# A change to a kernel

A Trainium2 kernel in raw Bass. Each change is traced through the code before it is run; then its result is given, and at the end why.

## The inputs

From the reference program:

~~~python
D_MODEL = 2048
BATCH = 1
SEQ = 256
DEPTH = 2
N_MEM = 256
HEAD_DIM = 128
N_MEM_HEADS = 4
MEM_W = N_MEM_HEADS * HEAD_DIM
MIX_W = D_MODEL - MEM_W
DN_HEADS = MIX_W // HEAD_DIM
DN_CHUNK = 64
CONV_W = 5
GM_GROUPS = MIX_W // HEAD_DIM
GM_CHUNK = 128
FFN_HIDDEN = 4 * D_MODEL
N_MIXERS = 2
N_DN_LAYERS = (DEPTH + 1) // 2
N_GM_LAYERS = DEPTH // 2
DN_IN = 4 * MIX_W + 4 * DN_HEADS + MEM_W
GM_IN = 2 * MIX_W + MEM_W
RMS_EPS = 1e-6
L2_EPS = 1e-6
kernel_name = "bidir_hybrid_deltanet_gmlp_memxattn"
_drawn_inputs = setup_inputs
def setup_inputs(seed: int = 0) -> dict:
    key = jax.random.key(seed)
    ks = jax.random.split(key, 24)
    f32 = jnp.float32
    nrm = lambda k, shape, scale: jax.random.normal(k, shape, f32) * scale
    gain = lambda k, shape: 1.0 + 0.05 * jax.random.normal(k, shape, f32)
    dt = jnp.exp(jax.random.uniform(ks[5], (N_DN_LAYERS, 2, DN_HEADS), f32)
                 * (np.log(0.1) - np.log(0.001)) + np.log(0.001))
    return {
        "x": nrm(ks[0], (BATCH, SEQ, D_MODEL), 1.0),
        "mem": nrm(ks[1], (BATCH, N_MEM, D_MODEL), 1.0),
        "mem_norm_g": gain(ks[2], (D_MODEL,)),
        "tok_norm_g": gain(ks[3], (DEPTH, D_MODEL)),
        "dn_w_in": nrm(ks[4], (N_DN_LAYERS, D_MODEL, DN_IN), D_MODEL ** -0.5),
        "dn_conv_w": nrm(ks[6], (N_DN_LAYERS, CONV_W, 3 * MIX_W), CONV_W ** -0.5),
        "dn_a_log": jnp.log(jax.random.uniform(ks[7], (N_DN_LAYERS, 2, DN_HEADS), f32, 1.0, 16.0)),
        "dn_dt_bias": dt + jnp.log(-jnp.expm1(-dt)),
        "dn_out_norm_g": gain(ks[8], (N_DN_LAYERS, HEAD_DIM)),
        "gm_w_in": nrm(ks[9], (N_GM_LAYERS, D_MODEL, GM_IN), D_MODEL ** -0.5),
        "gm_v_norm_g": gain(ks[10], (N_GM_LAYERS, MIX_W)),
        "gm_w_s": nrm(ks[11], (N_GM_LAYERS, GM_GROUPS, GM_CHUNK, GM_CHUNK), 0.5 * GM_CHUNK ** -0.5),
        "gm_b_s": gain(ks[12], (N_GM_LAYERS, GM_GROUPS, GM_CHUNK)),
        "mem_w_kv": nrm(ks[13], (DEPTH, D_MODEL, 2 * MEM_W), D_MODEL ** -0.5),
        "tok_w_out": nrm(ks[14], (DEPTH, MIX_W + MEM_W, D_MODEL), (MIX_W + MEM_W) ** -0.5),
        "ffn_norm_g": gain(ks[15], (DEPTH, D_MODEL)),
        "ffn_w1": nrm(ks[16], (DEPTH, D_MODEL, FFN_HIDDEN), D_MODEL ** -0.5),
        "ffn_w2": nrm(ks[17], (DEPTH, FFN_HIDDEN, D_MODEL), FFN_HIDDEN ** -0.5),
        "final_norm_g": gain(ks[18], (D_MODEL,)),
    }
def setup_inputs(seed=0):
    import zlib
    import numpy as np
    out = dict(_drawn_inputs(seed))
    spreads = {}
    factors = {'mem_norm_g': 8.0, 'gm_v_norm_g': 21.964, 'gm_b_s': 11.13, 'dn_out_norm_g': 3.748}
    for name, (base, spread) in spreads.items():
        noise = np.random.default_rng([zlib.crc32(name.encode()), seed]).standard_normal(out[name].shape)
        drawn = base * np.exp(spread * noise) if base else spread * noise
        out[name] = __import__('jax').numpy.asarray(drawn.astype(out[name].dtype))
    for name, factor in factors.items():
        out[name] = (out[name] * factor).astype(out[name].dtype)
    return out
~~~

## The kernel

This version passes the check below. Parts that the changes do not touch are left out, as marked.

~~~python
from contextlib import ExitStack
from itertools import chain
import numpy as np
import concourse.bass as bass
from concourse import mybir
F32 = mybir.dt.float32
F32R = mybir.dt.float32r
ACT = mybir.ActivationFunctionType
ALU = mybir.AluOpType
AX = mybir.AxisListType
P = 128
D = 2048
SEQ = 256
HD = 128
NH = 12
MIX = NH * HD
CONV = 5
HID = 8192
NB = 512
KT = D // P
SLABS = 8
# ... lines 22 to 24 left out
LEVELS = (2, 4, 8, 16, 32, 64)
# ... lines 26 to 49 left out
R_KV, R_QM, R_DN = 0, 2, 3
R_OUT = (19, 58)
# ... lines 52 to 58 stand in the diff
PART_A = (0, 1, 6, 7, 2, 3)
PART_B = (4, 5)
A_SMALL, A_MEMN, A_KT, A_XN, A_GATE, A_ATT0, A_DN = 0, 2, 10, 14, 22, 25, 37
DA, DD, DE, DF, DG, DH, DI = 0, 6, 10, 14, 18, 22, 26
DV = DI + 12
DFT = DI + 6 * len(LEVELS) + 2
DWV = DFT + 4
# ... lines 66 to 74 stand in the diff
A_WS = A_TN1 + 8
# ... lines 76 to 80 left out
assert DN_AUX % 4 == 0
# ... lines 82 to 93 stand in the diff
                  dn_out_norm_g, gm_w_in, gm_v_norm_g, gm_w_s, gm_b_s, mem_w_kv, tok_w_out, ffn_norm_g,
# ... lines 95 to 97 left out
    def sem(name):
        if name not in sem_of:
            sem_of[name] = ctx.enter_context(nc.semaphore(name))
        return sem_of[name]
    def sb(stack, name, shape, dt=F32):
        return stack.enter_context(nc.sbuf_tensor(name, shape, dt))
    with ctx:
        cst = sb(ctx, "cst", [P, C_ALL])
        dn = ExitStack()
        r1 = sb(dn, "r1", [P, 6192])
        tok = sb(dn, "tok", [P, 3, 2, NB])
# ... lines 109 to 121 left out
        before = ExitStack()
# ... lines 123 to 150 left out
        xT_hi, xT_lo = xT[:, :, 0], xT[:, :, 1]
# ... lines 152 to 157 left out
        mix = sb(ctx, "mix", [P, 2, MIX])
# ... lines 159 to 172 left out
        aux = [ctx.enter_context(nc.psum_tensor(f"aux{i}", [P, NB], F32)) for i in range(4)]
# ... lines 174 to 177 left out
        proj = projections[:, 0:3 * 2 * NB].rearrange("p (x m c) -> p x m c", x=3, m=2)
# ... lines 179 to 184 left out
        NT = r1[:, 0:2048].rearrange("p (d m h i) -> p d m h i", d=2, m=2, h=4)
# ... lines 186 to 190 left out
        S = state_out[:, 0].rearrange("p d (h i) -> p d h i", h=4)
# ... lines 192 to 206 left out
        moT = [memKT[:, layer] for layer in range(2)]
# ... lines 208 to 220 left out
        tile_used = sem("tile_used")
        result_drained = [sem("result_drained0"), sem("result_drained1")]
        aux_filled = [sem(f"aux_filled{i}") for i in range(4)]
# ... lines 224 to 230 stand in the diff
        def up_bank(R, j, f):
            return aux[f] if j else banks[(2 * (R % 2) + f) % 4]
        def filled(e, n, rounds=0):
            e.wait_ge(aux_filled[n % 4], rounds + (n // 4 + 1))
        def drained(e, n, rounds=0):
            e.wait_ge(aux_drained[n % 4], rounds + (n // 4 + 2))
        def may_fill(e, n, rounds=0):
            e.wait_ge(aux_drained[n % 4], rounds + (n // 4 + 1))
        def result(e, B):
            e.wait_ge(tile_used, B * 16 + 16)
        def norm_known(e, r):
            e.wait_ge(sem("rstd_ready"), 2 * r + 2)
        def slab_done(e, t):
            e.wait_ge(tile_used, 2 * t + 2)
# ... lines 245 to 247 left out
        def freed(ins, n):
            return ins.then_inc(aux_drained[n % 4], 1)
        def free_result(ins, m):
            return ins.then_inc(result_drained[m], 1)
        def beside(stages, steps, alone=()):
            n = 0
            for _ in steps:
                next(stages, None)
                n += 1
                while n in alone:
                    next(stages, None)
                    n += 1
            finish(stages)
# ... lines 261 to 265 left out
        def _(sp):
            def load(w, k0, n0, B, s):
                for kt in (2 * s, 2 * s + 1):
                    if isinstance(k0, int):
                        rows = w[k0 + kt * P:k0 + (kt + 1) * P]
                    else:
                        rows = w[bass.ds(k0 + kt * P, P)]
                    if not (isinstance(B, int) and 16 * B + kt < SLOTS):
                        sp.wait_ge(tile_used, B * 16 + (kt + 1 - SLOTS))
                    sp.dma_start(raw[:, kt % SLOTS], rows[:, bass.ds(n0, NB)]).then_inc(landed[kt % SLOTS], 16)
# ... lines 276 to 302 left out
            for half in range(2):
                cols = slice(half * (D // 2), (half + 1) * (D // 2))
                sp.dma_start(mem_tok[:, :, cols], mem_rows[:, :, cols]).then_inc(sem(f"mem_loaded{half}"), 16)
# ... lines 306 to 308 left out
            def load_x(half, name):
                cols = slice(half * (D // 2), (half + 1) * (D // 2))
                sp.dma_start(h[:, :, cols], x_rows[:, :, cols]).then_inc(sem(name), 16)
# ... lines 312 to 319 left out
            sp.dma_start(wg, dn_w_in[0][:, 4 * MIX:4 * MIX + 48].rearrange("(k p) n -> p k n", p=P)
# ... lines 321 to 336 stand in the diff
                for s in range(SLABS):
                    for kt in (2 * s, 2 * s + 1):
                        sp.wait_ge(tile_used, g * 80 + (16 * (B_DN1 + 3) + kt + 1 - SLOTS))
                        sp.dma_start(raw[:, kt % SLOTS],
                                     mem_w_kv[1][bass.ds(g * (D // 2) + kt % 8 * P, P), (1 - s // 4) * NB:(2 - s // 4) * NB]
# ... lines 342 to 350 stand in the diff
                    for p in part:
                        for k in range(2):
                            slot = (2 * t + k) % SLOTS
                            sp.wait_ge(tile_used, 2 * t + k + 1 - SLOTS)
# ... lines 355 to 361 left out
            sp.dma_start(ws[:], gm_w_s[0].rearrange("g i j -> i g j")).then_inc(sem("ws_loaded"), 16)
            sp.dma_start(vgain[:], gm_v_norm_g[0:1].broadcast_to([P, MIX])).then_inc(sem("vgain_loaded"), 16)
# ... lines 364 to 367 left out
            sp.wait_ge(sem("attention_split"), 2)
# ... lines 369 to 378 left out
        def _(pe):
            def slab(B, s, R, parity, kt0, act_hi, act_lo, first, last):
                for k in range(2):
                    kt = kt0 + k
                    slot = (2 * s + k) % SLOTS
                    pe.wait_ge(tiles_split, B * 16 + (2 * s + k + 1))
                    start = first and k == 0
                    for m in range(2):
                        if start:
                            pe.wait_ge(result_drained[m], R + 1)
                        acc = banks[2 * parity + m][:]
                        tokens = slice(m * P, (m + 1) * P)
                        pe.matmul(acc, act_hi[:, kt, tokens], w_hi[:, slot], start=start, stop=False)
                        pe.matmul(acc, act_hi[:, kt, tokens], w_lo[:, slot], start=False, stop=False)
                        mm = pe.matmul(acc, act_lo[:, kt, tokens], w_hi[:, slot], start=False,
                                       stop=last and k == 1)
                    mm.then_inc(tile_used, 1)
# ... lines 396 to 426 left out
            def transposes(n, pieces, rounds=0):
                may_fill(pe, n, rounds)
                for col, src in pieces:
                    w = src.shape[0]
                    t = pe.transpose(aux[n % 4][0:src.shape[1], col:col + w], src, cst[0:w, C_ID:C_ID + w])
                t.then_inc(aux_filled[n % 4], 1)
            def pair_transposes(n, src, p, rounds=0):
                transposes(n, [((k * 2 + m) * P, src[:, m, (2 * p + k) * P:(2 * p + k + 1) * P])
                               for k in range(2) for m in range(2)], rounds)
            def block_steps(B, R, fill=None):
                for s in range(SLABS):
                    if fill is not None:
                        drained(pe, fill[s])
                    slab(B, s, R, R % 2, 2 * s, xT_hi, xT_lo, s == 0, s == SLABS - 1)
                    yield
            def refill(fill, src, plan, R=None):
                for pairs in plan:
                    for p in pairs:
                        if R is not None:
                            for m in range(2):
                                pe.wait_ge(result_drained[m], R + p // 2 + 3)
                        pair_transposes(fill[p], src, p)
                    yield
            def keys():
                for m in range(2):
                    pe.wait_ge(result_drained[m], R_KV + 3)
                for hh in range(4):
                    transposes(A_KT + hh, [(m * P, ktok[:, 0, m, hh * P:(hh + 1) * P]) for m in range(2)])
# ... lines 455 to 461 stand in the diff
                for pairs in REFILL[1:]:
                    for p in pairs:
# ... lines 464 to 483 left out
            def gates():
# ... lines 485 to 487 left out
                for kt in range(KT):
                    mm = pe.matmul(aux[n % 4][0:96, :], wg_both[:, kt], xT[:, kt], start=kt == 0, stop=kt == KT - 1)
# ... lines 490 to 508 left out
            def attention(layer, n0, R):
# ... lines 510 to 515 left out
                for m in range(2):
                    for hp in range(2):
# ... lines 518 to 520 left out
                        for k in range(2):
                            mm = pe.matmul(aux[n % 4][:, k * 256:(k + 1) * 256], qT[:, 2 * hp + k, m * P:(m + 1) * P],
# ... lines 523 to 531 left out
                for hp in range(2):
                    n = n0 + 10 + hp
                    drained(pe, n0 + 6 + 2 * hp)
                    drained(pe, n0 + 7 + 2 * hp)
                    may_fill(pe, n)
                    for k in range(2):
                        for mt in range(2):
                            mm = pe.matmul(aux[n % 4][:, k * 256:(k + 1) * 256],
                                           memV[:, layer, mt, (2 * hp + k) * P:(2 * hp + k + 1) * P],
                                           probT[:, mt, 2 * hp + k, :], start=mt == 0, stop=mt == 1)
# ... lines 542 to 551 stand in the diff
                        mm = pe.matmul(bank(n)[part, i * width:(i + 1) * width], lhs(i), rhs(i), start=True, stop=True)
                    done(mm, n)
# ... lines 554 to 572 stand in the diff
                yield
                for _ in range(1 * roomy):
                    yield
                for X in range(2):
# ... lines 577 to 584 stand in the diff
                    done(pe.matmul(bank(DF + f)[:], ones, g_up[:, f].rearrange("p h i -> p (h i)"),
                                   start=True, stop=True), DF + f)
# ... lines 587 to 589 left out
                for m in range(2):
                    for hp in range(2):
                        n = DG + 2 * m + hp
                        fill(n)
                        for k in range(2):
                            hh = 2 * hp + k
                            mm = pe.matmul(bank(n)[:, k * 256:(k + 1) * 256], kqT[:, 1, hh, m * P:(m + 1) * P],
# ... lines 597 to 600 left out
                for d in range(2):
# ... lines 602 to 608 stand in the diff
                    yield
                two_of = lambda t, d, c: t[:, d, 2 * c:2 * c + 2, :].rearrange("p x j -> p (x j)")
                for l, s in enumerate(LEVELS):
                    even = lambda c, d: XL[:, d, c // 2, 2 * (c % 2):2 * (c % 2) + 2, :].rearrange(
                        "p h (b two s) -> p h b two s", two=2, s=s)[:, :, :, 0, :]
                    for d in range(2):
# ... lines 615 to 619 left out
                                pe.wait_ge(sem("x0_pool"), g * 4 + 4)
                        else:
                            have(level_aux(l - 1, d, "XY"))
# ... lines 623 to 629 stand in the diff
                        have(level_aux(l, d, "Y"))
                        have(level_aux(l, d, "XT"))
# ... lines 632 to 634 left out
                    yield
# ... lines 636 to 642 stand in the diff
                for n in range(4):
                    have(DFT + n)
# ... lines 645 to 673 left out
                for _ in range(3 * roomy):
# ... lines 675 to 682 stand in the diff
            def late_stream(g):
                for c in range(5):
# ... lines 685 to 696 stand in the diff
            with pe.Fori(0, 2) as g:
                beside(deltanet(g, A_DN, g * (DN_AUX // 4), True), late_stream(g))
            late_keys()
            def projection_part(part, t, R):
                for n in range(4):
                    for j, p in enumerate(part):
                        if p < 6:
                            drained(pe, mix_fill[0][p])
                        else:
                            pe.wait_ge(sem("attention_split"), 1)
# ... lines 707 to 725 stand in the diff
            def ffn(layer, next_steps, next_fill=None):
                for half in range(2):
# ... lines 728 to 734 left out
                    if half == 0:
                        for n in range(4):
                            drained(pe, A_RS[layer] - n)
# ... lines 738 to 809 left out
                        pe.wait_ge(sem("attention_split"), 2)
# ... lines 811 to 824 left out
        def _(act):
# ... lines 826 to 838 left out
            def block_steps(B, drain=None):
                for t in range(8 * B, 8 * B + SLABS):
                    split((t + 2) // 8, (t + 2) % 8)
                    if t % 8 == SLABS - 1 and drain is not None:
                        drain()
                    yield
            def copy_result(B, parity, m, dst, func=ACT.Copy, norm=None):
                norm_known(act, norm)
                result(act, B)
                k = norm in (N_MEM, N_V)
                free_result(act.activation(dst, banks[2 * parity + m][:], func, scale=rstd[:, k, m:m + 1]), m)
# ... lines 850 to 852 left out
            def operand_hi(n, p, gain):
                filled(act, n)
                if gain is None:
                    act.activation(xT_hi[:, 2 * p:2 * p + 2, :], pair(n), ACT.Copy).then_inc(sem("xT_hi_ready"), 2)
                else:
                    for k in range(2):
                        c = gain + (2 * p + k) * (gain != GN_OUT)
                        act.activation(xT_hi[:, 2 * p + k, :], aux[n % 4][:, k * SEQ:(k + 1) * SEQ], ACT.Copy,
                                       scale=gains[:, c:c + 1]).then_inc(sem("xT_hi_ready"), 1)
# ... lines 862 to 921 left out
            def attention(layer, n0):
# ... lines 923 to 944 left out
                for hp in range(2):
# ... lines 946 to 955 stand in the diff
                def squares(X):
# ... lines 957 to 977 left out
                squares(0)
# ... lines 979 to 984 stand in the diff
                for _ in range(1 * roomy):
                    yield
                yield
                for X in range(2):
                    for hp in range(2):
# ... lines 990 to 998 stand in the diff
                yield
                def odd_rows(s):
                    for d in range(2):
                        act.activation(NTodd[:, d].rearrange("p x (b s) -> p x b s", s=s),
                                       NT[:, d].rearrange("p m h (b two s) -> p (m h) b two s", two=2, s=s)[:, :, :, 1, :],
                                       ACT.Copy).then_inc(sem("odd_rows_ready"), 1)
                for m in range(2):
                    n = DH + 2 + m
                    fil(n)
# ... lines 1008 to 1016 stand in the diff
                for _ in range(1 * roomy):
                    yield
# ... lines 1019 to 1025 stand in the diff
                            act.wait_ge(sem("x0_pool"), g * 4 + 4)
                        act.activation(Xodd[:, d].rearrange("p x (b s) -> p x b s", s=s),
                                       XL[:, d].rearrange("p m h (b two s) -> p (m h) b two s", two=2, s=s)[:, :, :, 1, :],
                                       ACT.Copy).then_inc(sem("odd_columns_ready"), 1)
# ... lines 1030 to 1051 left out
                for d in range(2):
                    fil(DST + d)
                    free(act.activation(S[:, d], by_head(bank(DST + d)[:]), ACT.Copy), DST + d)
                yield
# ... lines 1056 to 1062 stand in the diff
                for _ in range(3 * roomy):
# ... lines 1064 to 1080 stand in the diff
                    split(g * 5 + (B_DN1 + (t + 2) // 8), (t + 2) % 8)
                    if t in (18, 19, 20, 21):
                        act.wait_ge(sem("late_mem_loaded"), g * 16 + 16)
                        for k in (2 * t - 36, 2 * t - 35):
# ... lines 1085 to 1092 stand in the diff
                beside(deltanet(g, A_DN, g * (DN_AUX // 4), True), late_stream(g))
            finish(keys(1, A_KT1))
            def out_part(t, count):
# ... lines 1096 to 1112 stand in the diff
                    if t == SLABS - 3:
# ... lines 1114 to 1199 left out
                act.activation(xT_hi[:, 12:16, :], moT[1], ACT.Copy).then_inc(sem("xT_hi_ready"), 4)
# ... lines 1201 to 1220 left out
        def _(dve):
# ... lines 1222 to 1241 left out
            def block_steps(B, drain=None):
                for t in range(8 * B, 8 * B + SLABS):
                    split((t + 2) // 8, (t + 2) % 8)
                    if t % 8 == SLABS - 1 and drain is not None:
                        drain()
                    yield
            def copy_result(B, parity, m, dst, norm):
                norm_known(dve, norm)
                result(dve, B)
                k = norm in (N_MEM, N_V)
                free_result(dve.tensor_scalar(dst, banks[2 * parity + m][:], rstd[:, k, m:m + 1], None, ALU.mult), m)
# ... lines 1253 to 1255 left out
            def operand_lo(n, p, gain, hi_count):
                dve.wait_ge(sem("xT_hi_ready"), hi_count)
                if gain is None:
                    freed(dve.tensor_tensor(xT_lo[:, 2 * p:2 * p + 2, :], aux[n % 4][:].rearrange("p (k t) -> p k t", k=2),
                                            xT_hi[:, 2 * p:2 * p + 2, :].bitcast(F32), ALU.subtract), n)
                else:
                    for k in range(2):
                        c = gain + (2 * p + k) * (gain != GN_OUT)
                        e = dve.scalar_tensor_tensor(out=xT_lo[:, 2 * p + k, :], in0=aux[n % 4][:, k * SEQ:(k + 1) * SEQ],
                                                     scalar=gains[:, c:c + 1], in1=xT_hi[:, 2 * p + k, :].bitcast(F32),
                                                     op0=ALU.mult, op1=ALU.subtract)
                        if k == 0:
                            e.then_inc(sem("xT_lo_half"), 1)
                    freed(e, n)
# ... lines 1270 to 1359 left out
            def attention(layer, n0):
# ... lines 1361 to 1372 left out
                for j in range(4):
                    drained(dve, n0 + 2 + j)
# ... lines 1375 to 1381 left out
                yield
# ... lines 1383 to 1393 stand in the diff
                    for i in steps:
# ... lines 1395 to 1429 left out
                convolve(1, 3)
# ... lines 1431 to 1436 stand in the diff
                for _ in range(1 * roomy):
                    yield
# ... lines 1439 to 1445 stand in the diff
                    free(dve.tensor_tensor(NT[:, f // 2, f % 2], heads(DF + f), g_big[:, f], ALU.subtract), DF + f)
# ... lines 1447 to 1449 left out
                for m in range(2):
                    for hp in range(2):
# ... lines 1452 to 1454 left out
                        for d in range(2):
                            dve.tensor_tensor(attnT[:, d, m, 2 * hp:2 * hp + 2, :], view[:, :, 0, :],
                                              NT[:, d, m, 2 * hp:2 * hp + 2, :], ALU.mult).then_inc(sem("attn_ready"), 1)
# ... lines 1458 to 1549 left out
                for m in range(2):
# ... lines 1551 to 1557 stand in the diff
                    dve.tensor_tensor(t, o[:, m], t, ALU.mult).then_inc(sem("mixed"), 1)
# ... lines 1559 to 1570 stand in the diff
                    split(g * 5 + (B_DN1 + (t + 2) // 8), (t + 2) % 8)
                    if t in (18, 19, 20, 21):
                        for k in (2 * t - 36, 2 * t - 35):
                            dve.wait_ge(sem("late_mem_hi"), g * 8 + (k + 1))
                            dve.scalar_tensor_tensor(out=late_mem_lo[:, k], in0=late_mem_raw[:, k],
                                                     scalar=gains[:, bass.ds(g * 8 + (GN_MEM + k), 1)],
                                                     in1=late_mem_hi[:, k].bitcast(F32), op0=ALU.mult, op1=ALU.subtract
# ... lines 1578 to 1591 stand in the diff
            with dve.Fori(0, 2) as g:
                beside(deltanet(g, A_DN, g * (DN_AUX // 4), True), late_stream(g))
            def out_part(part, t, R):
                for n in range(4):
                    for j in range(len(part)):
                        split((t + 2) // 8, (t + 2) % 8)
                        if j == len(part) - 1:
                            slab_done(dve, t)
                            dve.wait_ge(sem("x_reloaded"), 32)
                            for m in range(2):
                                v = h[:, m, n * NB:(n + 1) * NB]
# ... lines 1603 to 1621 stand in the diff
                for f in range(4):
# ... lines 1623 to 1628 left out
                if j == 0:
                    for m in range(2):
                        dve.wait_ge(result_drained[m], R + 4)
# ... lines 1632 to 1746 left out
                        dve.wait_ge(sem("xT_hi_ready"), 92)
                        dve.tensor_tensor(xT_lo[:, 12:16, :], moT[1], xT_hi[:, 12:16, :].bitcast(F32), ALU.subtract
                                          ).then_inc(sem("attention_split"), 1)
# ... lines 1750 to 1765 left out
        def _(pool):
# ... lines 1767 to 1770 left out
            def norm(r, width=D):
# ... lines 1772 to 1784 left out
            pool.wait_ge(sem("gate_exps"), 6)
            for hp in range(2):
                drained(pool, A_ATT0 + 10 + hp)
            def deltanet(g, base, rnd, roomy=False):
                fil = lambda n: filled(pool, base + n, rnd)
                have = lambda n: drained(pool, base + n, rnd)
                heads = lambda v: v.unsqueeze(2).broadcast_to([P, 4, P])
                over = lambda v: v.unsqueeze(1).broadcast_to([P, 4, P])
                flat = lambda t: t.rearrange("p m h -> p (m h)")
                def decay_operands(f):
# ... lines 1795 to 1797 left out
                                       ).then_inc(sem("decay_operands"), 1)
                    c = (C_BIGF, C_BIGB)[d]
                    pool.tensor_tensor(g_big[:, f], over(cst[:, c:c + P]), heads(gs[:, 2 * (G_GC + m) + d, :]), ALU.add
                                       ).then_inc(sem("decay_operands"), 1)
                for c in (0, 2 + SEQ):
                    pool.memset(qk_pad[:, :, :, c:c + 2], 0.0).then_inc(sem("padded"), 1)
                pool.tensor_copy(gs[:], gall[:, :, bass.ds(g * 4, 4)]).then_inc(sem("group_gates"), 1)
# ... lines 1805 to 1814 left out
                for m in range(2):
# ... lines 1816 to 1818 left out
                    pool.tensor_tensor(dst, NT[:, 1, m], over(cst[:, C_M1L:C_M1L + P]), ALU.mult).then_inc(sem("x0_pool"), 1)
                    pool.wait_ge(sem("x0_pool"), g * 4 + (2 * m + 1))
                    pool.tensor_tensor(dst, dst, over(ident), ALU.add).then_inc(sem("x0_pool"), 1)
# ... lines 1822 to 1824 left out
                pool.wait_ge(sem("out_sums"), g * 3 + 3)
                pool.tensor_tensor(flat(rs[:, 2]), flat(ss[:, 2]), neg_half[:], ALU.pow).then_inc(sem("out_rstd"), 1)
                pool.wait_ge(sem("mixed"), g * 2 + 2)
            with pool.Fori(0, 2) as g:
                deltanet(g, A_DN, g * (DN_AUX // 4))
            deltanet(2, A_DN2, 0)
            def square_hidden(layer, half, it, j):
                pool.wait_ge(sem("activated"), half * 8 + it * 2 + (16 * layer + j + 1))
                t = relu[:, j].rearrange("p m n -> p (m n)")
# ... lines 1834 to 1868 left out
~~~

## The check

Each version is built for the chip and then run in the instruction-level simulator with its race detector on. The run must end, and the outputs must be finite and agree with the reference within bounds. A version can fail by a data race, a semaphore race, a deadlock, NaN or inf, wrong values, a read of memory that it has not written, or a refusal by the build. The simulator fills memory that was never written with NaN and refuses most reads of bytes that still belong to an earlier tile.

## Change 1, to the kernel above

~~~diff
--- before.py
+++ after.py
@@ -52,7 +52,8 @@
 R_FFN = (27, 62)
 R_GM = 51
 B_QM, B_DN, B_GM = 2, 3, 53
-B_DN1 = B_DN + 4
+B_DN1 = B_DN + 3
+B_Z2 = B_DN1 + 10
 LATE = ("z", "e0", "e1", "q", "k", "v")
 B_OUT = (17, 60)
 B_FFN = (21, 64)
@@ -66,9 +67,11 @@
 DST, DO1, DKS, DQS, DWR, DO2 = DWV + 4, DWV + 6, DWV + 8, DWV + 10, DWV + 12, DWV + 14
 DN_AUX = DO2 + 2
 A_KT1 = A_DN + 2 * DN_AUX
-A_MIX0 = A_KT1 + 4
-A_DN2 = A_MIX0 + 4
-A_MIX0B = A_DN2 + DN_AUX
+A_DN2 = A_KT1 + 4
+DMA0, DMA2 = DD + 2, DF
+A_MIX0 = A_DN2 + DMA0
+A_MIX0A = A_DN2 + DMA2 + 2
+A_MIX0B = A_DN2 + DN_AUX + 4
 A_FN0 = A_MIX0B + 2
 A_RS0 = A_FN0 + 8
 A_TN1 = A_RS0 + 1
@@ -82,12 +85,13 @@
 REFILL = ((), (0,), (1,), (2,), (3,), (4,), (5,), (), (), (6, 7))
 REFILL_OUT = ((), (), (0,), (1,), (2,), (3,), (), (4,), (5,), (6, 7))
 REFILL_FIRST = ((2,), (3,), (4,), (5,), (6,), (7,))
-ALONE = range(16, 28)
-FIRST = 2
+ALONE = (19, 21, 23, 25)
 MIX_REFILL = ((), (0,), (1,), (2,), (3,), (), (), (), (), (4,), (5,))
 N_MEM, N_X, N_FFN0, N_TOK1, N_V, N_FFN1, N_FINAL = range(7)
 GN_MEM, GN_TOK, GN_FFN, GN_OUT, GN_BS = 0, 16, 48, 80, 81
 N_SMALL = 93
+def last_shift(n):
+    return 2 * (n >= DMA0) + 2 * (n >= DMA2)
 def level_aux(l, direction, what):
     return DI + 6 * l + 2 * (l > 1) + {"Y": 0, "XT": 2, "XY": 4}[what] + direction
 def encoder_trunk(nc, x, mem, mem_columns, consts, mem_norm_g, tok_norm_g, dn_w_in, dn_conv_w, dn_a_log, dn_dt_bias,
@@ -224,7 +228,7 @@
         aux_drained = [sem(f"aux_drained{i}") for i in range(4)]
         mem_fill = [A_MEMN + p for p in range(8)]
         x_fill = [A_XN + p for p in range(8)]
-        mix_fill = [[A_MIX0 + p for p in range(4)] + [A_MIX0B, A_MIX0B + 1],
+        mix_fill = [[A_MIX0, A_MIX0 + 1, A_MIX0A, A_MIX0A + 1, A_MIX0B, A_MIX0B + 1],
                     [A_MIX1 + p for p in range(6)]]
         ffn_fill = [[a + p for p in range(8)] for a in (A_FN0, A_FN1)]
         tok1_fill = [A_TN1 + p for p in range(8)]
@@ -321,16 +325,16 @@
                          ).then_inc(sem("gate_weights_loaded"), 16)
             sp.dma_start(cst[:, P:], consts[:, P:]).then_inc(sem("consts_loaded"), 16)
             stream(dn_w_in[0], 4 * MIX + 48, B_QM, 1)
-            for c, X in enumerate((3, 0, 1, 2)):
+            for X in range(3):
                 for s in range(SLABS):
-                    load(dn_w_in[0], 0, X * MIX, B_DN + c, s)
+                    load(dn_w_in[0], 0, X * MIX, B_DN + X, s)
             norm_known(sp, N_X)
             with sp.Fori(0, 2) as g:
                 sp.wait_ge(tile_used, g * 80 + (16 * B_DN1 - 16))
                 sp.dma_start(late_mem_raw, mem_columns[bass.ds(g * (D // 2), D // 2)].rearrange("(k p) t -> p k t", p=P)
                              ).then_inc(sem("late_mem_loaded"), 16)
                 for s in range(SLABS):
-                    load(dn_w_in[0], 0, g * NB + (3 * MIX + NB), g * 5 + B_DN1, s)
+                    load(dn_w_in[0], 0, g * NB + 3 * MIX, g * 5 + B_DN1, s)
                 for c in range(2):
                     for s in range(SLABS):
                         load(dn_w_in[0], 0, g * NB + (c * MIX + NB), g * 5 + (B_DN1 + 1 + c), s)
@@ -342,9 +346,10 @@
                                      ).then_inc(landed[kt % SLOTS], 16)
                 for s in range(SLABS):
                     load(dn_w_in[0], 0, g * NB + (2 * MIX + NB), g * 5 + (B_DN1 + 4), s)
-            sp.wait_ge(tile_used, 16 * (B_DN1 + 9))
-            load_x(0, "x_reloaded")
-            load_x(1, "x_reloaded")
+            for s in range(SLABS):
+                load(dn_w_in[0], 0, 2 * NB + 3 * MIX, B_Z2, s)
+                if s in (3, 6):
+                    load_x(s // 6, "x_reloaded")
             t = 8 * B_OUT[0]
             for part in (PART_A, PART_B):
                 for n in range(4):
@@ -455,7 +460,7 @@
                 yield
             def late_keys():
                 for m in range(2):
-                    pe.wait_ge(result_drained[m], R_DN + 4 + 10 + 3)
+                    pe.wait_ge(result_drained[m], R_DN + 16)
                 for hh in range(4):
                     transposes(A_KT1 + hh, [(m * P, late_k[:, m, hh * P:(hh + 1) * P]) for m in range(2)])
             def x_refill():
@@ -542,10 +547,16 @@
                     mm.then_inc(aux_filled[n % 4], 1)
                 yield
             def deltanet(g, base, rnd, roomy=False):
-                bank = lambda n: aux[(base + n) % 4]
-                fill = lambda n: may_fill(pe, base + n, rnd)
-                have = lambda n: drained(pe, base + n, rnd)
-                done = lambda mm, n: mm.then_inc(aux_filled[(base + n) % 4], 1)
+                at = lambda n: base + n + (0 if roomy else last_shift(n))
+                bank = lambda n: aux[at(n) % 4]
+                fill = lambda n: may_fill(pe, at(n), rnd)
+                have = lambda n: drained(pe, at(n), rnd)
+                done = lambda mm, n: mm.then_inc(aux_filled[at(n) % 4], 1)
+                def mix_pairs(*pairs):
+                    if not roomy:
+                        pe.wait_ge(sem("mixed"), 2 * (pairs[0] // 2) + 2)
+                        for p in pairs:
+                            pair_transposes(mix_fill[0][p], mix, p)
                 def product(n, lhs, rhs, width, mats, part=slice(0, P)):
                     fill(n)
                     for i in range(mats):
@@ -554,19 +565,20 @@
                 def by_tokens(X, n0):
                     pe.wait_ge(sem("silu_done"), g * 3 + (X + 1))
                     for m in range(2):
-                        transposes(base + n0 + m,
+                        transposes(at(n0 + m),
                                    [(k * P, conv[X][:, k, m * P:(m + 1) * P]) for k in range(4)], rnd)
                 for X in range(3):
                     for m in range(2):
-                        pe.wait_ge(result_drained[m], g * 6 + (R_DN + X + 4))
+                        pe.wait_ge(result_drained[m], g * 6 + (R_DN + X + 3))
                     for hp in range(2):
-                        pair_transposes(base + DA + 2 * X + hp, proj[:, X], hp, rnd)
+                        pair_transposes(at(DA + 2 * X + hp), proj[:, X], hp, rnd)
                     yield
                 for _ in range(1 * roomy):
                     yield
                 by_tokens(0, DD)
                 yield
                 yield
+                mix_pairs(0, 1)
                 yield
                 by_tokens(1, DD + 2)
                 yield
@@ -577,8 +589,9 @@
                     for m in range(2):
                         have(DD + 2 * X + m)
                     for hp in range(2):
-                        pair_transposes(base + DE + 2 * X + hp, tok[:, X], hp, rnd)
-                yield
+                        pair_transposes(at(DE + 2 * X + hp), tok[:, X], hp, rnd)
+                yield
+                mix_pairs(2, 3)
                 for f in range(4):
                     fill(DF + f)
                     pe.wait_ge(sem("decay_operands"), g * 8 + (2 * f + 1))
@@ -602,7 +615,7 @@
                     for m in range(2):
                         have(DG + 2 * m)
                         have(DG + 2 * m + 1)
-                        transposes(base + DH + 2 * d + m, [(k * P, NT[:, d, m, k, :]) for k in range(4)], rnd)
+                        transposes(at(DH + 2 * d + m), [(k * P, NT[:, d, m, k, :]) for k in range(4)], rnd)
                 yield
                 yield
                 for _ in range(1 * roomy):
@@ -623,7 +636,7 @@
                         product(level_aux(l, d, "Y"), lambda c: two_of(NTodd, d, c), lambda c: even(c, d), P, 4)
                     for d in range(2):
                         pe.wait_ge(sem("odd_columns_ready"), g * 2 * len(LEVELS) + (2 * l + d + 1))
-                        transposes(base + level_aux(l, d, "XT"),
+                        transposes(at(level_aux(l, d, "XT")),
                                    [(c * P, two_of(Xodd, d, c)) for c in range(4)], rnd)
                     yield
                     for d in range(2):
@@ -636,7 +649,7 @@
                 have(level_aux(len(LEVELS) - 1, 0, "XY"))
                 for m in range(2):
                     for hp in range(2):
-                        transposes(base + DFT + 2 * m + hp,
+                        transposes(at(DFT + 2 * m + hp),
                                    [(k * P, XL[:, 0, m, 2 * hp + k, :]) for k in range(2)], rnd)
                 yield
                 have(level_aux(len(LEVELS) - 1, 1, "XY"))
@@ -675,8 +688,10 @@
                     yield
                 yield
                 yield
+                mix_pairs(4, 5)
+                yield
             def heads_stream():
-                for c in range(4):
+                for c in range(3):
                     for s in range(SLABS):
                         slab(B_DN + c, s, R_DN + c, (R_DN + c) % 2, 2 * s, xT_hi, xT_lo, s == 0, s == SLABS - 1)
                         yield
@@ -685,12 +700,12 @@
                     B = g * 5 + (B_DN1 + c)
                     for s in range(SLABS):
                         if c == 3:
-                            r = R_DN + 7 + s // 4
+                            r = R_DN + 6 + s // 4
                             if s < 4:
                                 pe.wait_ge(sem("late_mem_split"), g * 8 + (2 * s + 2))
                             slab(B, s, g * 6 + r, r % 2, 2 * (s % 4), late_mem_hi, late_mem_lo, s % 4 == 0, s % 4 == 3)
                         else:
-                            r = R_DN + 4 + c + (c > 3)
+                            r = R_DN + 3 + c + (c > 3)
                             slab(B, s, g * 6 + r, r % 2, 2 * s, xT_hi, xT_lo, s == 0, s == SLABS - 1)
                         yield
             beside(chain(gates(), attention(0, A_ATT0, R_QM)), heads_stream())
@@ -707,19 +722,11 @@
                         slab(t // 8, t % 8, R + n, (R + n) % 2, 2 * p, xT_hi, xT_lo, j == 0, j == len(part) - 1)
                         t += 1
                         yield
-            pe.wait_ge(sem("mixed"), 2)
-            for p in range(2):
-                pair_transposes(A_MIX0 + p, mix, p)
-            part_a = projection_part(PART_A, 8 * B_OUT[0], R_OUT[0])
-            for _ in range(FIRST):
-                next(part_a)
-            pe.wait_ge(sem("mixed"), 4)
-            for p in range(2, 4):
-                pair_transposes(A_MIX0 + p, mix, p)
-            beside(deltanet(2, A_DN2, 0), part_a, ALONE)
-            pe.wait_ge(sem("mixed"), 6)
-            for p in range(4, 6):
-                pair_transposes(mix_fill[0][p], mix, p)
+            def last_gates():
+                for s in range(SLABS):
+                    slab(B_Z2, s, R_OUT[0] - 1, (R_OUT[0] - 1) % 2, 2 * s, xT_hi, xT_lo, s == 0, s == SLABS - 1)
+                    yield
+            beside(deltanet(2, A_DN2, 0), chain(last_gates(), projection_part(PART_A, 8 * B_OUT[0], R_OUT[0])), ALONE)
             beside(refill(ffn_fill[0], h, REFILL_OUT, R_OUT[0] + 4),
                    chain(projection_part(PART_B, 8 * B_OUT[0] + 24, R_OUT[0] + 4),
                          first_up(0)))
@@ -946,10 +953,19 @@
                     copy_aux(n0 + 10 + hp, moT[layer][:, 2 * hp:2 * hp + 2, :], src=pair(n0 + 10 + hp))
                 yield
             def deltanet(g, base, rnd, roomy=False):
-                fil = lambda n: filled(act, base + n, rnd)
-                bank = lambda n: aux[(base + n) % 4]
+                at = lambda n: base + n + (0 if roomy else last_shift(n))
+                fil = lambda n: filled(act, at(n), rnd)
+                bank = lambda n: aux[at(n) % 4]
                 halves = lambda n: bank(n)[:].rearrange("p (k t) -> p k t", k=2)
-                free = lambda ins, n: freed(ins, base + n)
+                free = lambda ins, n: freed(ins, at(n))
+                def mix_pairs(*pairs):
+                    if not roomy:
+                        for p in pairs:
+                            operand_hi(mix_fill[0][p], p, GN_OUT)
+                def attention_part():
+                    if not roomy:
+                        slab_done(act, 8 * B_Z2 + 7)
+                        act.activation(xT_hi[:, 12:16, :], moT[0], ACT.Copy).then_inc(sem("xT_hi_ready"), 4)
                 def silu(X):
                     act.wait_ge(sem("conv_tap"), g * 48 + 16 * (X + 1))
                     act.activation(conv[X], conv[X], ACT.Silu).then_inc(sem("silu_done"), 1)
@@ -979,6 +995,7 @@
                 yield
                 yield
                 silu(1)
+                mix_pairs(0, 1)
                 yield
                 squares(1)
                 yield
@@ -990,9 +1007,11 @@
                         n = DE + 2 * X + hp
                         fil(n)
                         free(act.activation(kqT[:, X, 2 * hp:2 * hp + 2, :], halves(n), ACT.Copy), n)
-                yield
+                attention_part()
+                yield
+                mix_pairs(2, 3)
                 for f in range(4):
-                    drained(act, base + DF + f, rnd)
+                    drained(act, at(DF + f), rnd)
                     act.activation(NT[:, f // 2, f % 2], NT[:, f // 2, f % 2], ACT.Exp).then_inc(sem("decay_ready"), 1)
                 yield
                 yield
@@ -1008,9 +1027,9 @@
                     act.wait_ge(sem("x0_pool"), g * 4 + (2 * m + 1))
                     free(act.activation(NT[:, 1, m].rearrange("p h i -> p (h i)"), bank(n)[:], ACT.Copy), n)
                 for m in range(2):
-                    drained(act, base + DG + 2 * m, rnd)
-                    drained(act, base + DG + 2 * m + 1, rnd)
-                    drained(act, base + DH + 2 + m, rnd)
+                    drained(act, at(DG + 2 * m), rnd)
+                    drained(act, at(DG + 2 * m + 1), rnd)
+                    drained(act, at(DH + 2 + m), rnd)
                 odd_rows(LEVELS[0])
                 yield
                 yield
@@ -1019,7 +1038,7 @@
                 for l, s in enumerate(LEVELS):
                     for d in range(2):
                         if l > 0:
-                            drained(act, base + level_aux(l - 1, d, "XY"), rnd)
+                            drained(act, at(level_aux(l - 1, d, "XY")), rnd)
                         elif d == 0:
                             act.wait_ge(sem("x0_vector"), g * 2 + 2)
                         else:
@@ -1056,7 +1075,7 @@
                 yield
                 yield
                 for d in range(2):
-                    drained(act, base + DO2 + d, rnd)
+                    drained(act, at(DO2 + d), rnd)
                 for m in range(2):
                     act.activation(sq[:, m], by_head(o[:, m]), ACT.Square).then_inc(sem("out_squares"), 1)
                 yield
@@ -1064,17 +1083,18 @@
                     yield
                 yield
                 yield
-            def heads_drain(B, R, c, group):
-                if c == 0:
-                    for m in range(2):
-                        copy_result(B, R % 2, m, mix[:, m, bass.ds(group * NB, NB)], ACT.Silu, N_X)
-                else:
-                    copy_result(B, R % 2, 0, proj[:, c - 1, 0, :], norm=N_X)
+                mix_pairs(4, 5)
+                yield
+            def gates_drain(B, R, group):
+                for m in range(2):
+                    copy_result(B, R % 2, m, mix[:, m, bass.ds(group * NB, NB)], ACT.Silu, N_X)
+            def heads_drain(B, R, X):
+                copy_result(B, R % 2, 0, proj[:, X, 0, :], norm=N_X)
             def heads_stream():
                 for t in range(8 * B_DN, 8 * B_DN1):
                     split((t + 2) // 8, (t + 2) % 8)
                     if t % 8 == SLABS - 1:
-                        heads_drain(t // 8, R_DN + t // 8 - B_DN, t // 8 - B_DN, 0)
+                        heads_drain(t // 8, R_DN + t // 8 - B_DN, t // 8 - B_DN)
                     yield
             def late_stream(g):
                 for t in range(40):
@@ -1085,8 +1105,10 @@
                             act.activation(late_mem_hi[:, k], late_mem_raw[:, k], ACT.Copy,
                                            scale=gains[:, bass.ds(g * 8 + (GN_MEM + k), 1)]).then_inc(sem("late_mem_hi"), 1)
                     c = t // 8
-                    if t % 8 == SLABS - 1 and c != 3:
-                        heads_drain(g * 5 + (B_DN1 + c), R_DN + 4 + c + (c > 3), c - (c > 3), g + 1)
+                    if t == SLABS - 1:
+                        gates_drain(g * 5 + B_DN1, R_DN + 3, g)
+                    elif t % 8 == SLABS - 1 and c != 3:
+                        heads_drain(g * 5 + (B_DN1 + c), R_DN + 3 + c + (c > 3), c - 1 - (c > 3))
                     yield
             beside(chain(gates(), attention(0, A_ATT0)), heads_stream())
             with act.Fori(0, 2) as g:
@@ -1096,17 +1118,8 @@
                 for t in range(t, t + count):
                     split((t + 2) // 8, (t + 2) % 8)
                     yield
-            for p in range(2):
-                operand_hi(A_MIX0 + p, p, GN_OUT)
-            act.activation(xT_hi[:, 12:16, :], moT[0], ACT.Copy).then_inc(sem("xT_hi_ready"), 4)
-            part_a = out_part(8 * B_OUT[0], 24)
-            for _ in range(FIRST):
-                next(part_a)
-            for p in range(2, 4):
-                operand_hi(A_MIX0 + p, p, GN_OUT)
-            beside(deltanet(2, A_DN2, 0), part_a, ALONE)
-            for p in range(4, 6):
-                operand_hi(mix_fill[0][p], p, GN_OUT)
+            beside(deltanet(2, A_DN2, 0), chain(block_steps(B_Z2, lambda: gates_drain(B_Z2, R_OUT[0] - 1, 2)),
+                                                out_part(8 * B_OUT[0], 24)), ALONE)
             def first_up(layer):
                 for t in range(SLABS):
                     split(B_FFN[layer] + (t + 2) // 8, (t + 2) % 8)
@@ -1383,11 +1396,21 @@
                 yield
                 yield
             def deltanet(g, base, rnd, roomy=False):
-                fil = lambda n: filled(dve, base + n, rnd)
-                have = lambda n: drained(dve, base + n, rnd)
-                bank = lambda n: aux[(base + n) % 4]
+                at = lambda n: base + n + (0 if roomy else last_shift(n))
+                fil = lambda n: filled(dve, at(n), rnd)
+                have = lambda n: drained(dve, at(n), rnd)
+                bank = lambda n: aux[at(n) % 4]
                 heads = lambda n: by_head(bank(n)[:])
-                free = lambda ins, n: freed(ins, base + n)
+                free = lambda ins, n: freed(ins, at(n))
+                def mix_pairs(*pairs):
+                    if not roomy:
+                        for p in pairs:
+                            operand_lo(mix_fill[0][p], p, GN_OUT, 32 + 2 * (p + 1) + 4 * (p > 1))
+                def attention_part():
+                    if not roomy:
+                        dve.wait_ge(sem("xT_hi_ready"), 40)
+                        dve.tensor_tensor(xT_lo[:, 12:16, :], moT[0], xT_hi[:, 12:16, :].bitcast(F32), ALU.subtract
+                                          ).then_inc(sem("attention_split"), 1)
                 beta = lambda m, d, hh: gs[:, 2 * (G_BETA + m) + d, hh:hh + 1]
                 taps = sem("conv_tap")
                 def convolve(X, *steps):
@@ -1431,6 +1454,7 @@
                 yield
                 dve.wait_ge(sem("v_padded"), g * 2 + 2)
                 convolve(2, 0)
+                mix_pairs(0, 1)
                 yield
                 square_sums(1)
                 yield
@@ -1439,7 +1463,9 @@
                 normalise(1)
                 yield
                 convolve(2, 1)
-                yield
+                attention_part()
+                yield
+                mix_pairs(2, 3)
                 for f in range(4):
                     fil(DF + f)
                     dve.wait_ge(sem("decay_operands"), g * 8 + (2 * f + 2))
@@ -1551,7 +1577,7 @@
                     om = by_head(o[:, m])
                     dve.tensor_tensor(om, om, rows(rs[:, 2, m], P), ALU.mult).then_inc(sem("out_normed"), 1)
                 for m in range(2):
-                    dve.wait_ge(result_drained[m], g * 6 + (R_DN + 3))
+                    dve.wait_ge(result_drained[m], g * 6 + (R_DN + 6))
                 for m in range(2):
                     dve.wait_ge(sem("out_normed"), g * 2 + (m + 1))
                     t = mix[:, m, bass.ds(g * NB, NB)]
@@ -1559,12 +1585,14 @@
                 dve.wait_ge(sem("mixed"), g * 2 + 2)
                 yield
                 yield
+                mix_pairs(4, 5)
+                yield
             def heads_stream():
                 for t in range(8 * B_DN, 8 * B_DN1):
                     split((t + 2) // 8, (t + 2) % 8)
-                    c = t // 8 - B_DN
-                    if t % 8 == SLABS - 1 and c > 0:
-                        copy_result(t // 8, (R_DN + c) % 2, 1, proj[:, c - 1, 1, :], N_X)
+                    X = t // 8 - B_DN
+                    if t % 8 == SLABS - 1:
+                        copy_result(t // 8, (R_DN + X) % 2, 1, proj[:, X, 1, :], N_X)
                     yield
             def late_stream(g):
                 for t in range(40):
@@ -1578,14 +1606,14 @@
                                                      ).then_inc(sem("late_mem_split"), 1)
                     c = t // 8
                     if t in (27, 31):
-                        r = R_DN + 7 + t // 28
+                        r = R_DN + 6 + t // 28
                         dve.wait_ge(tile_used, g * 80 + (16 * B_DN1 + 2 * t + 2))
                         for m in range(2):
                             dst = late_sums[t // 28][:, m]
                             free_result(dve.scalar_tensor_tensor(out=dst, in0=banks[2 * (r % 2) + m][:], scalar=rstd[:, 1, m:m + 1],
                                                                  in1=dst, op0=ALU.mult, op1=ALU.add), m)
                     if t % 8 == SLABS - 1 and c in (1, 2, 4):
-                        copy_result(g * 5 + (B_DN1 + c), (R_DN + 4 + c + (c > 3)) % 2, 1, proj[:, c - 1 - (c > 3), 1, :], N_X)
+                        copy_result(g * 5 + (B_DN1 + c), (R_DN + 3 + c + (c > 3)) % 2, 1, proj[:, c - 1 - (c > 3), 1, :], N_X)
                     yield
             beside(chain(gates(), attention(0, A_ATT0)), heads_stream())
             dve.wait_ge(sem("late_sums_cleared"), 2)
@@ -1603,19 +1631,7 @@
                                 free_result(dve.tensor_tensor(v, v, banks[2 * ((R + n) % 2) + m][:], ALU.add), m)
                         t += 1
                         yield
-            for p in range(2):
-                operand_lo(A_MIX0 + p, p, GN_OUT, 32 + 2 * (p + 1))
-            dve.wait_ge(sem("xT_hi_ready"), 40)
-            dve.tensor_tensor(xT_lo[:, 12:16, :], moT[0], xT_hi[:, 12:16, :].bitcast(F32), ALU.subtract
-                              ).then_inc(sem("attention_split"), 1)
-            part_a = out_part(PART_A, 8 * B_OUT[0], R_OUT[0])
-            for _ in range(FIRST):
-                next(part_a)
-            for p in range(2, 4):
-                operand_lo(A_MIX0 + p, p, GN_OUT, 36 + 2 * (p + 1))
-            beside(deltanet(2, A_DN2, 0), part_a, ALONE)
-            for p in range(4, 6):
-                operand_lo(mix_fill[0][p], p, GN_OUT, 44 + 2 * (p - 3))
+            beside(deltanet(2, A_DN2, 0), chain(block_steps(B_Z2), out_part(PART_A, 8 * B_OUT[0], R_OUT[0])), ALONE)
             residual(dve, R_OUT[0] + 4)
             def relu_result(layer, n, R, j):
                 drained(dve, A_RS[layer])
~~~

### Trace

1. Hunks, in order.
- Constants: B_DN1 7→6, B_Z2=16; A_MIX0 and A_DN2 renumbered, A_MIX0A added, A_MIX0B redefined; ALONE changed; `last_shift` added.
- mix_fill: pairs 2,3 move to A_MIX0A.
- SP: three head blocks, the gate columns inside the loop, a last gate block, x reload inside that block.
- PE: late_keys wait; `at(n)` in deltanet; mix_pairs at three places; rounds shifted; last_gates.
- ACT: `at(n)`, mix_pairs, attention_part, gates_drain, heads_drain.
- DVE: `at(n)`, mix_pairs, attention_part, gate wait, rounds.
- Pool: no hunk.

2. Blocks. Heads use 3,4,5; the loop uses `g * 5 + B_DN1 + c`, so 6..10 and 11..15; B_Z2=16; B_OUT[0]=17. No gap and no overlap. `split` looks two slabs ahead, and block_steps(B_Z2) continues where late_stream stops. Closed.

3. Rounds. A start waits `result_drained[m], R + 1`, so a drained round r leaves r+3. Heads use rounds 3,4,5. In the loop, c=0 uses 6, c=1 and 2 use 7 and 8, the memory block uses 9 and 10, and v uses 11; g=1 adds 6; Z2 is 18; output starts at 19. For projection waits `g * 6 + (R_DN + X + 3)`, g=0 X=0 needs 6 = 3+3. At g=1 X=2 needs 14 = 11+3. At g=2 X=2 needs 20 = 17+3. late_keys needs 19 = 16+3. All agree.

4. Is the gate in mix before DVE multiplies it? DVE waits `g * 6 + (R_DN + 6)`: 9, 15, 21. Gate rounds 6, 12, 18 leave exactly those. ACT drains them at the eighth stream step, long before the end of deltanet. The destination is group g in the loop and group 2 in gates_drain(B_Z2, 18, 2). Each group is written before it is read.

5. Aux numbering in the last group. DD=6 and DMA0=8, so indices 0..7 stay and mix pairs 0,1 take A_DN2+8,9. Indices 8..13 become 10..15; A_MIX0A gives A_DN2+16,17; DF=14 becomes 18. The end is A_DN2+DN_AUX+4 = A_MIX0B. PE issues pairs 0,1 after by_tokens(0) and before by_tokens(1, DD+2), and pairs 2,3 just before DF. Fill order matches the numbers, and A_FN0 keeps its old value. For PE, ACT and DVE the renumbering is sound.

6. Can the mix operand overwrite xT while Z2 still needs it? PE issues mix_pairs(0,1) in its sixth stage, after slabs 0..5. xT pairs 0 and 1 belong to slabs 0 and 1. The Trainium skill's TensorE page says matmuls complete in program order, so ACT's `filled` covers them. The rows 12:16 wait on `slab_done(act, 8 * B_Z2 + 7)`, that is tile_used 272. Pairs 2,3 come in the tenth stage, after all eight slabs. Closed.

7. DVE counts: p=0,1 wait 34, 36; the attention part 40; p=2,3 wait 42, 44; p=4,5 wait 46, 48. ACT increments 4, then 4, then 4, then 4 from 32. Equal. PE's `mixed` waits 2, 4, 6 fit the groups.

8. x reload. The explicit wait at 16*(old B_DN1+9)=256 is gone. The first reload now follows load s=3, which waits 256+8-SLOTS. SLOTS is in an omitted line; with 8 slots the old value returns exactly. The aliases of h are not printed either. No fault is shown here. Likewise late_mem_raw's wait is 80 instead of 96 for g=0, and its aliases are omitted.

9. Stream order: 8 gate steps plus 24 part-A steps make 32, with four extra stages. Part A reaches p=6 at step 11 and p=2 at step 13, after the ninth- and tenth-stage producers. The final pairs 4,5 follow `mixed`. No printed wait runs ahead of its producer on another queue.

10. Does every engine that waits on aux numbers use the shift? PE, ACT and DVE define `at(n)`. Pool still has `have = lambda n: drained(pool, base + n, rnd)` and is still called as `deltanet(2, A_DN2, 0)`. For n ≥ 14 the true number in that call is base+n+4, so Pool's wait is on the same bank, one count too low.

11. What does that weaken? Pool reads `NT[:, 1, m]` in `pool.tensor_tensor(dst, NT[:, 1, m], over(cst[:, C_M1L:C_M1L + P]), ALU.mult)`. NT is written by DVE at DF (`free(... NT[:, f // 2, f % 2] ... DF + f)`), by ACT's Exp, then finished by DVE under the DG banks. PE and ACT both guard NT with `have`/`drained` on DG+2m and DG+2m+1 before using the finished matrix. DG=18, so Pool's unshifted base+18+j is now the number of DF+j (14+4=18). A Pool wait on DG in this form passes when DVE has only subtracted into NT, before Exp and before the product.

12. The three lines before that Pool operation are omitted, so the exact wait there is not visible. Does a printed line close it anyway? `decay_operands` is Pool's own increment, and `x0_pool` is what ACT waits for before it copies over NT. Neither orders Pool after DVE's DG product. The printed Pool lambdas are the only aux waits the engine has, and the finished NT is released by aux_drained on DG. The engines are independent instruction streams in the Trainium skill's overview, so being later in the code gives no order.

13. Consequence for groups 0 and 1: none, since roomy leaves numbers unshifted there. In group 2, Pool's read of NT[:,1,m] would overlap ACT's Exp write and DVE's multiply with nothing between them. A wait that is too low does not hang, so the detector meets the unordered read and write before any output is compared.

14. Forecast: block, round, operand and fill counts close on three engines. The ranking fault is Pool's unshifted aux number in the last group, most likely a data race on NT. The remaining doubt is the omitted Pool wait, with the aliases of step 8 a lesser one.

Verdict before the run: it fails with a data race (chance of passing: 27 in 100).

### Result

The version failed with a data race.

~~~text
RaceCondition: Single-core race (core 0)
READ(r1) without proper synchronization with prior op WRITE(r1) which is DVE instruction #766, but this READ is only synchronized with DVE instructions through #765.
Prior Instruction I-19379 : DVE TensorTensor wait:S[decay_operands]>=22 out=[dt.float32@r1_set+1024:[[6192, 128], [1, 512]]] in=[dt.float32@aux1_set:[[512, 128], [1, 512]], dt.float32@state_out_set+1024:[[2048, 128], [1, 512]]] op=AluOpType.subtract  update:S[aux_drained1]++1
Current Instruction I-22761 :  PL TensorTensor wait:S[aux_drained0]>=59 out=[dt.float32@r1_set+3072:[[6192, 128], [1, 512]]] in=[dt.float32@r1_set+1024:[[6192, 128], [1, 512]], dt.float32@cst_set+640:[[1408, 128], [0, 4], [1, 128]]] op=AluOpType.mult  update:S[x0_pool]++1
~~~

## Trying a fix

Steps 10 to 12 found this. With A_DN2 = 209, Pool's `aux_drained0>=59` is unshifted base+19 = 228, DG+1's unshifted number, which the shift gives to DF+1. DVE's write with `decay_operands>=22` on aux1 is DF+2, number 229. The shifted DG+1 is 232 and needs 60.

~~~diff
--- before.py
+++ after.py
@@ -1803,6 +1803,7 @@
                 drained(pool, A_ATT0 + 10 + hp)
             def deltanet(g, base, rnd, roomy=False):
-                fil = lambda n: filled(pool, base + n, rnd)
-                have = lambda n: drained(pool, base + n, rnd)
+                at = lambda n: base + n + (last_shift(n) if base == A_DN2 else 0)
+                fil = lambda n: filled(pool, at(n), rnd)
+                have = lambda n: drained(pool, at(n), rnd)
                 heads = lambda v: v.unsqueeze(2).broadcast_to([P, 4, P])
                 over = lambda v: v.unsqueeze(1).broadcast_to([P, 4, P])
~~~

Both Pool lambdas now follow the last group's numbers, so the wait on DG+1 becomes 60 and covers Exp and DVE's product. Pool's loop call passes no `roomy`, so the shift is chosen by `base == A_DN2` and groups 0 and 1 keep their counts. Remaining risks are an omitted Pool wait that bypasses the lambdas, or a later fault in the operand refills, output projection or x reload that this race hid. Chance of passing: 82 in 100.

The patched version passed the check.

The run confirms that Pool's wait was the fault and meets no further one; the patched version was not run on a chip. The patch cures it: Pool waits for the shifted number, with no wait added and nothing of the change given up. The forecast's "covers Exp and DVE's product" rests on left-out lines: the printed DVE multiply reads `NT` and writes `attnT`. `roomy=True` in Pool's loop call is another place to select the shift.

## Why change 1 failed

The rule is that a read of bytes another engine wrote has to wait for a count that this write's own completion, or something ordered after it, supplies. The race message states it, and the Trainium skill's overview says that engines run in parallel and synchronize only through semaphores; a chip could therefore read stale `NT` (not run). Before the change every engine used `base + n`, so Pool's wait on `DG+1` named a drain after all four of `DF`.

The trace in hindsight. The forecast was right. Step 10 decided it, by finding Pool's unshifted `base + n`, and step 11's "Pool's unshifted base+18+j is now the number of DF+j" holds.

Step 11 understates the fault at "passes when DVE has only subtracted into NT". That fits m=1 if its left-out waits are on `DG+2` and `DG+3`, whose unshifted numbers now name `DF+2` and `DF+3`. For m=0 the reported wait names `DF+1`, so the subtraction into `NT[:, 1, 0]`, which is `DF+2`, is not awaited. Step 13's "ACT's Exp write and DVE's multiply" misses the reported pair, which is that subtraction and Pool's read.

Steps 11 to 13 rested on left-out lines for Pool's wait and for a DVE product into `NT`. The message settles the wait for m=0; the product stays unseen. Step 12's "The printed Pool lambdas are the only aux waits the engine has" is false as written: Pool also waits in the printed `drained(pool, A_ATT0 + 10 + hp)`. That wait belongs to the earlier attention part and does not order the read. The passing run shows no fault from the omitted aliases and `SLOTS` of step 8.

To carry over. When a change renumbers shared bank uses on some engines, recompute the bank and count of every wait on the engines it leaves untouched, and find which use that count now belongs to.
